# A change to a kernel

A Trainium2 kernel in raw Bass. Each change is traced through the code before it is run; then its result is given, and at the end why.

## The inputs

From the reference program:

~~~python
D_MODEL = 2048
BATCH = 1
SEQ = 256
DEPTH = 2
N_A_LAYERS = DEPTH // 2
N_B_LAYERS = DEPTH - N_A_LAYERS
SSM_WIDTH = D_MODEL // 2
SSM_GROUP = 16
SSM_GROUPS = SSM_WIDTH // SSM_GROUP
SSM_STATE = 64
DT_MIN = 0.001
DT_MAX = 0.1
N_HEADS = 16
HEAD_DIM = 128
N_KV_HEADS = 4
HEADS_PER_KV = N_HEADS // N_KV_HEADS
ATTN_WIDTH = N_HEADS * HEAD_DIM
KV_WIDTH = N_KV_HEADS * HEAD_DIM
N_BRANCH = 3
CMP_BLOCK = 32
CMP_STRIDE = 16
SEL_BLOCK = 64
N_SELECT = 16
WINDOW = 512
Q_BLOCK = 64
B_IN_WIDTH = ATTN_WIDTH * (1 + N_BRANCH) + N_BRANCH * N_HEADS
LN_EPS = 1e-5
DEEPNORM_ALPHA = (2 * DEPTH) ** 0.25
DEEPNORM_BETA = (8 * DEPTH) ** -0.25
MASK_VALUE = -1e30
FORCE_SCORE = 1e6
N_RET_HEADS = D_MODEL // (2 * HEAD_DIM)
N_NA_HEADS = D_MODEL // (2 * HEAD_DIM)
N_DIFF_HEADS = D_MODEL // (2 * HEAD_DIM)
N_X_HEADS = 4
X_HEAD_DIM = 128
N_MEM = 256
GRID_W = 64
NA_WIN_ROWS = 8
NA_WIN_COLS = 16
RET_CHUNK = 128
ATTN_BLOCK = 128
FFN_HIDDEN = -((-8 * D_MODEL) // (3 * 256)) * 256
def setup_inputs(seed=0):
    out = dict(first_inputs(seed))
    for name, value in second_inputs(seed + 1).items():
        if name != "x":
            out[name + "_2"] = value
    return out
def setup_inputs(seed=0):
    import zlib
    import numpy as np
    out = dict(_drawn_inputs(seed))
    spreads = {}
    factors = {'a_lam_re': 64.0,
     'a_lam_im': 48.056,
     'a_log_dt': 50.376,
     'a_b_re': 64.0,
     'a_b_im': 64.0,
     'a_c_re': 64.0,
     'a_c_im': 64.0,
     'a_b_glu': 8.0,
     'cmp_pos_k': 8.0,
     'cmp_pos_v': 8.0,
     'norm_xattn_g_2': 8.0,
     'norm_mem_g_2': 8.0,
     'norm_ffn_g_2': 2.766,
     'ret_out_g_2': 5.851,
     'na_q_g_2': 8.0,
     'na_k_g_2': 8.0,
     'na_rpb_2': 3.428,
     'diff_q_g_2': 7.781,
     'diff_k_g_2': 5.177,
     'lambda_k2_2': 3.317,
     'diff_out_g_2': 5.717,
     'xq_g_2': 8.0,
     'xk_g_2': 8.0}
    for name, (base, spread) in spreads.items():
        noise = np.random.default_rng([zlib.crc32(name.encode()), seed]).standard_normal(out[name].shape)
        drawn = base * np.exp(spread * noise) if base else spread * noise
        out[name] = jnp.asarray(drawn.astype(out[name].dtype))
    for name, factor in factors.items():
        out[name] = (out[name] * factor).astype(out[name].dtype)
    return out
~~~

## The kernel

This version passes the check below. Parts that the changes do not touch are left out, as marked.

~~~python
import math
from itertools import chain as join
from contextlib import ExitStack
import numpy as np
import concourse.bass as bass
from concourse import mybir
F32 = mybir.dt.float32
F32R = mybir.dt.float32r
ALU = mybir.AluOpType
ACT = mybir.ActivationFunctionType
AX_X = mybir.AxisListType.X
P = 128
D = 2048
T = 256
MT = T // P
# ... lines 16 to 24 left out
NH = 16
DH = 128
# ... lines 27 to 31 left out
H8 = 8
# ... lines 33 to 36 left out
XH = 4
# ... lines 38 to 40 left out
DEPTH = 2
ALPHA = (2 * DEPTH) ** 0.25
LN_EPS, RMS_EPS = 1e-5, 1e-6
SCALE = DH ** -0.5
# ... lines 45 to 61 left out
        self.eng, self.sem, self.n = eng, sem, 0
    def add(self, ins):
        ins.then_inc(self.sem, 1)
        self.n += 1
    def settle(self):
        self.eng.wait_ge(self.sem, self.n)
class Dense:
    def __init__(self, plan, src, kt, cols, blocks, chunks, style, iters=1, hidden=False, joined=False):
        self.src, self.kt, self.cols, self.blocks, self.style = src, kt, cols, blocks, style
# ... lines 71 to 93 left out
def program(nc, a, out):
    ctx = ExitStack()
    with ctx:
        def sb(name, *shape, dt=F32):
            return ctx.enter_context(nc.sbuf_tensor(name, list(shape), dt))
        def ps(name, *shape):
            return ctx.enter_context(nc.psum_tensor(name, list(shape), F32))
        def sem(name):
            return ctx.enter_context(nc.semaphore(name))
# ... lines 103 to 119 left out
        mem_kT = sb("mem_kT", P, DEPTH, XH, T)
        mem_v = sb("mem_v", P, DEPTH, MT, XH * DH)
        score = sb("score", P, 2, 512)
        probT = sb("probT", P, 2, 512)
        ident = sb("ident", P, P)
        flip = sb("flip", P, P)
        mean_of = sb("mean_of", P, P)
        causal = sb("causal", P, MT, T)
        earlier = sb("earlier", P, MT, T)
        later = causal
        time_row = earlier[:, 0, :]
# ... lines 131 to 138 left out
        colsA = sb("colsA", P, P)
# ... lines 140 to 143 left out
        lam = sb("lam", P, 8)
# ... lines 145 to 149 left out
        spare = sb("spare", P, KVH * DH)
        vcmp = spare[0:NCMP, :].rearrange("p (g d) -> p g d", g=KVH)
        rpb_pad = sb("rpb_pad", H8 * RPB_R, P)
        mark = sb("mark", P, 1)
        stats = sb("stats", P, MT, 24)
        moments = sb("moments", P, MT, 2)
        mean_sq = sb("mean_sq", P, MT)
# ... lines 157 to 162 stand in the diff
        rpb_dram = nc.dram_tensor("rpb_scratch", [H8 * RPB_R, P], F32, kind="Internal").ap()
        acc = ps("acc", P, 4, 512)
        psA = ps("psA", P, 2, 512)
        psB = ps("psB", P, 512)
        psC = ps("psC", P, 512)
        turn_banks = [psA[:, 0, :], psA[:, 1, :], psB[:, :], psC[:, :]]
        def area(at, *shape):
            n = int(np.prod(shape))
            v = arena[:, at:at + n]
            if len(shape) == 2:
                return v.rearrange("p (a b) -> p a b", a=shape[0])
            if len(shape) == 3:
                return v.rearrange("p (a b c) -> p a b c", a=shape[0], b=shape[1])
            return v
        hs = area(10752, MT, D)
        rowsA, rowsB, rowsC = area(8192, P), area(8320, P), area(8448, P)[0:64, :]
        uT, zT5, glT = (area(2048 * k, 8, T) for k in range(3))
        gT = uT
        s5_sin, s5_cos = ([area(4096 + 1024 * k + 512 * c, 2, T) for k in range(2)] for c in range(2))
        s5_work = [[area(6144 + 2048 * k + 512 * c, 2, T) for c in range(4)] for k in range(2)]
        b_raw, bbar_t = area(6144, 2, 512), area(7168, 512)
        turned_bc = [area(10240, 4, P), spare[:, :].rearrange("p (a b) -> p a b", a=4)]
        wide_bc = mem_v[:, 1].rearrange("p m d -> p (m d)")[:, 0:512].rearrange("p (a b) -> p a b", a=4)
        bbar = score
        c_raw = probT
        ln_rows = area(0, 2, D)
        kcT = area(0, KVH + 1, T)
        vcT = area(1280, KVH + 1, T)
        ksT = area(2560, KVH, T)
        kwT = area(3584, KVH, T)
        v_slc = area(4608, MT, 512)
        v_win = area(5632, MT, 512)
        qT = area(6656, NH // 2, T)
        zT = area(8704, NH // 2, T)
        gate_w = area(8704, FT, NGATE)
        oT = area(10752, NH, T)
        rqT, rkT, rgT = (area(2048 * k, H8, T) for k in range(3))
        rv = area(6144, MT, H8 * DH)
# ... lines 201 to 206 stand in the diff
        silu_g, hid_f, up_left = (ffn_tmp[:, k, :, :] for k in range(3))
        A_RE, A_IM, A_DT, A_D, A_BGLU = 0, 32, 64, 96, 104
        (C_RET, C_NAQ, C_NAK, C_DQ, C_DK, C_DO, C_XQ, C_XK, C_LAM) = (
# ... lines 210 to 234 left out
        sq_ready, mean_ready, hroot_ready, normed = (
            sem("squares_ready"), sem("head_mean_ready"), sem("head_root_ready"), sem("heads_normed"))
        diag_ready, spread_ready = sem("diagonals_ready"), sem("factors_spread")
        scores_ready, biased, max_ready, exp_ready = (
            sem("scores_ready"), sem("scores_biased"), sem("max_ready"), sem("exp_ready"))
# ... lines 240 to 245 stand in the diff
        phase_ready, trig_ready, bu_ready, bu_read = (
            sem("s5_phase_ready"), sem("s5_trig_ready"), sem("s5_bu_ready"), sem("s5_bu_read"))
# ... lines 248 to 281 left out
        kv_mem = [(feat(a["w_xkv_2"][l], 0, XH, joined=False), tok(a["w_xkv_2"][l], 1, 1, 4)) for l in range(DEPTH)]
# ... lines 283 to 290 left out
        for hh in range(2):
            b_q.append(feat(a["b_w_in"][0], 8 * hh, 8, 2))
            b_z.append([feat(a["b_w_in"][0], NH * (r + 1) + 8 * hh, 8, 2, joined=False) for r in range(BRANCHES)])
# ... lines 294 to 303 left out
        def tail(l):
            xq = feat(a["w_xq_2"][l], 0, XH)
# ... lines 306 to 317 left out
        c_q, c_k = feat(a["w_in_c_2"][0], 0, NH, 4), feat(a["w_in_c_2"][0], NH, NH, 4)
# ... lines 319 to 321 left out
        def attn(q, k, K, v, mode, bias=None, gate=None, first=True, last=True, halves=1, **more):
            return dict(q=q, k=k, K=K, v=v, mode=mode, bias=bias, gate=gate, first=first, last=last,
                        halves=halves, **more)
        nsa = []
        for hh in range(2):
            nsa.append([])
            for r in range(BRANCHES):
                part = []
                for h8 in range(NH // 2):
                    h = hh * (NH // 2) + h8
                    g = h // (NH // KVH)
                    gate = gates[:, :, r * NH + h:r * NH + h + 1].rearrange("p m o -> p (m o)")
                    if r == 0:
                        u = attn(qT[:, h8, :], kcmpT[:, g, :], NCMP, lambda t, o, g=g: vcmp[:, g, :], "bias",
                                 cmp_mask[:, :, :], gate)
                    else:
                        kk, vv = ((ksT, v_slc), (kwT, v_win))[r - 1]
                        u = attn(qT[:, h8, :], kk[:, g, :], T,
                                 lambda t, o, g=g, vv=vv: vv[:, t, g * DH:(g + 1) * DH], "bias",
                                 causal[:, :, :], gate, causal=True)
                    u.update(fin="gate", r=r, h=h, h8=h8, output_after=(b_z[hh][r], h8 // 2))
                    if hh == 1 and r == 0 and h8 == 0:
                        u.update(scores_after=b_q[1])
                    part.append(u)
# ... lines 346 to 359 stand in the diff
        groups = units = 0
        for part in (*nsa[0], *nsa[1], na, xat[0], dif, xat[1]):
            for u in part:
                u["n"], u["group"] = units, groups
# ... lines 364 to 383 stand in the diff
                  RMS_FFN[1]: 7}
        STATS_IN_DRAIN = [LN1, LN2, RMS_XA[0], RMS_FFN[0], RMS_MIX[1], RMS_XA[1], RMS_FFN[1]]
# ... lines 386 to 409 left out
        def take_left(act, ph, i, c, dst):
            act.wait_ge(blocks_done, ph.blocks_before(i, c, ph.blocks))
            first = 2 * ph.pair(c)
            act.copy(dst, acc[:, first:first + 2, 0:T]).then_inc(left_out, 1)
# ... lines 414 to 427 left out
        SPLITS = [(src, n, *into(H, L, first, n)) for src, n, H, L, first in (
            (gT, 8, geluH, geluL, 0), (glT, 8, actH, actL, 0), (oT, NH, actH, actL, 0), (rgT, H8, actH, actL, 0),
            (nqT, H8, actH, actL, H8), (xoT, XH, actH, actL, 0), (dqT, NH, actH, actL, 0),
            (xoT, XH, actH, actL, 0))]
# ... lines 432 to 434 left out
        rows = [
# ... lines 436 to 440 left out
            (rowsA[C_NAQ:C_NAQ + 1, :], a["na_q_g_2"]),
# ... lines 442 to 525 left out
        def _(pool):
# ... lines 527 to 645 left out
            pool.dma_start(gate_w, a["b_w_in"][0, :, NH * DH * (1 + BRANCHES):].rearrange(
# ... lines 647 to 654 left out
            chain.add(pool.iota(later[:, :, :], [[-P, MT], [1, T]], base=0, channel_multiplier=-1,
                                allow_small_or_imprecise_dtypes=True))
            chain.settle()
            chain.add(pool.tensor_scalar(earlier[:, :, :], later[:, :, :], -1.0, 0.0, ALU.mult, ALU.max))
            chain.settle()
            pool.tensor_scalar(later[:, :, :], later[:, :, :], 0.0, None, ALU.max).then_inc(lags_made, 1)
# ... lines 661 to 664 left out
            pool.wait_ge(ro_copied, H8)
            for r in range(ROWS):
                for h in range(H8):
                    src = bass.AP(tensor=rpb_dram.tensor,
                                  offset=(h * RPB_R + WIN_R - 1 - r) * P,
                                  ap=[[1, GRID], [P, ROWS], [1, GRID]])
# ... lines 671 to 676 stand in the diff
                for _ in turn_steps(call, src, rms):
                    pass
            def turn_steps(call, src, rms=None):
                for k in range(FT // 2):
                    if rms is not None and k % (FT // 4) == 0:
                        for m in range(MT):
                            pe.wait_ge(scaled[m], 2 * SCALED[rms] - 1 + k // (FT // 4))
# ... lines 684 to 696 left out
            def one_block(ph, i, c, b, turn_call=None, splits=(), hidden_before=None):
                xH, xL = (geluH, geluL) if ph is s5_glu else (hidH, hidL) if ph.hidden else (actH, actL)
# ... lines 699 to 704 left out
                if ph.style == "tok":
# ... lines 706 to 710 left out
                    for t in range(ph.kt):
                        k = b * ph.kt + t
                        for m in range(MT):
                            rows = slice(m * P, (m + 1) * P)
                            for n, (x, w) in enumerate(((xH, high), (xH, low), (xL, high))):
                                ins = pe.matmul(pair[:, m, :], x[:, k, rows], w[:, t, :],
                                                start=k == 0 and n == 0, stop=k == last_k and n == 2)
                elif ph.joined:
                    bank = pair[:, b, :]
                    for t in range(ph.kt):
                        if turn_call is not None and i == 0 and c == 0 and b == 0:
# ... lines 722 to 726 left out
                else:
                    for f in range(ph.cols // P):
                        dst = pair[:, 0, (b + f) * T:(b + f + 1) * T]
                        for t in range(ph.kt):
                            if turn_call is not None and i == 0 and c == 0 and b == 0:
# ... lines 732 to 748 left out
            def head_means(part):
                for t in range(len(part) + 2):
                    yield
                    if t < len(part):
# ... lines 753 to 755 left out
                        if n >= 2:
                            pe.wait_ge(hroot_ready, n - 1)
                        squares = [score[:, n % 2, j * P:(j + 1) * P] for j in range(2 * MT)]
                        if u["wide"]:
                            for m in range(MT):
                                for f in range(2):
                                    ins = pe.matmul(psA[:, n % 2, m:m + 1], squares[f * MT + m],
# ... lines 763 to 779 stand in the diff
                    if t < len(part):
                        u = part[t]
# ... lines 782 to 784 left out
                        if n >= 2:
                            pe.wait_ge(biased, n - 1)
                        for m, at, K in spans(u):
                            ins = pe.matmul(psA[:, n % 2, at:at + K], u["q"][:, m * P:(m + 1) * P],
# ... lines 789 to 791 left out
                    if 0 <= t - 1 < len(part):
# ... lines 793 to 797 left out
                        for m, at, K in spans(u):
                            for kt in range(-(-K // P)):
                                w = min(P, K - kt * P)
                                to = kt * T + (0 if "causal" in u and kt == 1 else m * P)
                                ins = pe.transpose(psB[0:w, to:to + P],
                                                   score[:, n % 2, at + kt * P:at + kt * P + w], ident[:, :])
                        ins.then_inc(probs_turned, 1)
                    if 0 <= t - 2 < len(part):
# ... lines 806 to 813 left out
                        for o in range(u["halves"]):
                            for kt in range(kts):
                                w = min(P, K - kt * P)
                                first = P if "causal" in u and kt == 1 else 0
                                ins = pe.matmul(psC[:, o * T + first:(o + 1) * T], u["v"](kt, o),
                                                probT[0:w, n % 2, kt * T:(kt + 1) * T - first],
# ... lines 820 to 830 left out
            pe.transpose(psA[:, 0, 0:P], rowsA[:, :], ident[:, :])
            pe.transpose(psA[:, 1, 0:P], rowsB[:, :], ident[:, :])
            pe.transpose(psB[:, 0:64], rowsC[:, :], ident[0:64, 0:64]).then_inc(cols_turned, 1)
# ... lines 834 to 836 left out
            pe.matmul(psC[:, 0:2], mean_of[:, :], lam[:, 0:2], start=True, stop=True).then_inc(lam_sum, 1)
# ... lines 838 to 913 left out
            for m in range(MT):
                for k in range(FT):
                    for part, (x, w) in enumerate(((actH, gateH), (actH, gateL), (actL, gateH))):
                        ins = pe.matmul(psB[:, m * NGATE:(m + 1) * NGATE], x[:, k, m * P:(m + 1) * P], w[:, k, :],
# ... lines 918 to 920 left out
            pe.matmul(psC[:, 0:KVH * NCMP], w2[:, 0, :], cmp_hid[:, 0, :], start=True, stop=True)\
# ... lines 922 to 924 left out
            for g in range(KVH):
                ins = pe.matmul(psC[0:NCMP, g * DH:(g + 1) * DH], cmp_hid[:, 1, g * NCMP:(g + 1) * NCMP],
# ... lines 927 to 942 left out
            def retention():
                for t in range(H8 + 1):
                    if t < H8:
                        if t >= 2:
                            pe.wait_ge(rs_decayed, t - 1)
                        for m in range(MT):
                            ins = pe.matmul(psA[:, t % 2, m * T:(m + 1) * T], rkT[:, t, m * P:(m + 1) * P],
# ... lines 950 to 952 left out
                    if t >= 1:
# ... lines 954 to 957 left out
                        for m in range(MT):
                            ins = pe.matmul(psC[:, 0:T], rv[:, m, h * DH:(h + 1) * DH],
                                            score[:, h % 2, m * T:(m + 1) * T], start=m == 0, stop=m == MT - 1)
                        ins.then_inc(ro_ready, 1)
            def turn_biases():
                for h in range(H8):
# ... lines 964 to 966 left out
                    pe.matmul(psA[:, h % 2, :], flip[:, :], table[:, h, :], start=True, stop=True)\
                        .then_inc(bias_turned, 1)
# ... lines 969 to 975 stand in the diff
            await_chunks(pe, ab_nv)
            alternate(attend(na), block_steps(ab_rg), [1] * 8)
            dense(ab_out, splits=[S_RET, S_NA])
            def tail_pe(l):
                xq, xo, parts = layers[l]
# ... lines 981 to 987 stand in the diff
                turn(TURN_FFN[l], hs, RMS_FFN[l])
                for k, (ffn_in, ffn_out) in enumerate(parts):
                    dense(ffn_in, TURN_FFN[l] if k == 0 else None)
                    dense(ffn_out, hidden_before=(l * FFN_T + sum(FFN_PARTS[:k])) // 2)
            tail_pe(0)
            turn(TURN_MIX[1], hs, RMS_MIX[1])
# ... lines 994 to 1000 stand in the diff
            tail_pe(1)
        @block.scalar
        def _(act):
            chain = Chain(act, act_step)
            def root_of_mean_square(call, eps):
                act.wait_ge(ms_ready, call + 1)
                act.activation(root[:, :], mean_sq[:, :], ACT.Sqrt, bias=consts[:, eps:eps + 1])\
                    .then_inc(root_ready, 1)
            def rms_rows(call, src):
                root_of_mean_square(call, 0)
                act.wait_ge(rstd_ready, call + 1)
                for k in range(2):
                    cols = slice(k * D // 2, (k + 1) * D // 2)
                    act.activation(hs[:, 1, cols], src[:, 1, cols], ACT.Identity, scale=rstd[:, 1:2])\
# ... lines 1015 to 1018 left out
            def turn_steps(call, gain=None):
                for n in range(8 * call, 8 * call + 8):
                    act.wait_ge(turned, n + 1)
                    for f in range(2):
                        bank = turn_bank(n)[:, f * T:(f + 1) * T]
                        k = 2 * (n - 8 * call) + f
                        scale = 1.0 if gain is None else colsB[:, gain + k:gain + k + 1]
                        act.activation(actH[:, k, :], bank, ACT.Identity, scale=scale).then_inc(turned_h, 1)
                    if n % 2 == 1:
                        yield
            def split(which, ready=None):
                src, n, high, _ = SPLITS[which]
                for k in range(0, n, 4):
                    if ready is not None:
# ... lines 1033 to 1035 left out
            def split_weights(slot, split_slot, number, landings, first):
# ... lines 1037 to 1039 left out
                for k in range(2):
                    cols = slice(k * HALF, (k + 1) * HALF)
                    act.copy(wH[:, split_slot, cols], ring[:, slot, cols]).then_inc(h_made, 1)
            def split_at(n):
                split_weights(n % SLOTS, n % SPLIT_SLOTS, n, 16 * (n // SLOTS + 1), n)
            def one_block(ph, i, c, b, fn):
# ... lines 1046 to 1051 left out
                elif b == ph.blocks - 1 and fn is not None:
# ... lines 1053 to 1064 left out
            def head_roots(part):
                for t in range(len(part) + 2):
# ... lines 1067 to 1075 left out
                    if 0 <= t - 1 < len(part):
                        u = part[t - 1]
# ... lines 1078 to 1086 stand in the diff
            def attend(part):
                for t in range(len(part) + 3):
                    if t < len(part):
                        u = part[t]
                        n = u["n"]
                        act.wait_ge(max_ready, n + 1)
# ... lines 1093 to 1099 stand in the diff
                        u = part[t - 1]
                        n, K = u["n"], u["K"]
# ... lines 1102 to 1106 left out
                        act.copy(probT[0:w, n % 2, 0:size], psB[0:w, 0:size]).then_inc(probT_ready, 1)
# ... lines 1108 to 1110 left out
            def small_numbers():
                act.wait_ge(cols_turned, 1)
                act.copy(colsA[:, :], psA[:, 0, 0:P]).then_inc(cols_copied, 1)
                act.copy(colsB[:, :], psA[:, 1, 0:P]).then_inc(cols_copied, 1)
                act.copy(colsC[:, :], psB[:, 0:64]).then_inc(cols_copied, 1)
                yield
                act.wait_ge(lam_sum, 1)
                act.activation(lam[:, 2:4], psC[:, 0:2], ACT.Exp, scale=float(P)).then_inc(lam_exp, 1)
                act.wait_ge(lg_abs, 1)
                chain.add(act.activation(decay[:, 2, :], decay[:, 2, :], ACT.Exp, scale=-1.0))
                chain.settle()
                act.activation(decay[:, 2, :], decay[:, 2, :], ACT.Ln, bias=consts[:, 3:4]).then_inc(lg_ln, 1)
                chain.add(act.activation(ssm[:, 0, :], colsA[:, A_DT:A_DT + 32], ACT.Exp))
# ... lines 1124 to 1129 left out
                act.activation(ssm[:, 4, :], ssm[:, 3, :], ACT.Sin, scale=TURN).then_inc(s5_trig0, 1)
                chain.add(act.activation(ssm[:, 5, :], ssm[:, 3, :], ACT.Abs))
                chain.settle()
                act.activation(ssm[:, 5, :], ssm[:, 5, :], ACT.Sin, scale=-TURN, bias=consts[:, 2:3])\
# ... lines 1134 to 1142 left out
            def s5_trig(q):
                sin, cos = s5_sin[q % 2], s5_cos[q % 2]
                act.wait_ge(phase_ready, q + 1)
                act.activation(sin, cos, ACT.Sin, scale=TURN).then_inc(trig_ready, 1)
                chain.add(act.activation(cos, cos, ACT.Abs))
                chain.settle()
                act.activation(cos, cos, ACT.Sin, scale=-TURN, bias=consts[:, 2:3]).then_inc(trig_ready, 1)
            def s5_turned(i):
                act.wait_ge(z_turned, i + 1)
                act.copy(turned_bc[i % 2], psB[:, :].rearrange("p (a b) -> p a b", a=4)).then_inc(z_copied, 1)
# ... lines 1153 to 1186 left out
            def glu_gate(i, c, src):
                for f in range(2):
                    ft = 2 * c + f
                    ins = act.activation(glT[:, ft, :], src[:, f, :], ACT.Sigmoid,
                                         bias=colsA[:, A_BGLU + ft:A_BGLU + ft + 1])
# ... lines 1192 to 1203 left out
            act.copy(mark[:, :], consts[:, 0:1]).then_inc(h_made, 2 * len(W1_BLOCKS))
            split_at(W1_BLOCKS.stop)
            for s in range(2):
                act.wait_ge(cmp_bias_ready, s + 1)
                act.activation(cmp_hid[:, s, :], psA[:, s, 0:KVH * NCMP], ACT.Gelu_apprx_tanh,
                               bias=cmp_bias[:, s:s + 1]).then_inc(cmp_hid_ready, 1)
            act.wait_ge(gate_w_landed, 16)
            act.copy(gateH[:, :, :], gate_w).then_inc(gate_h, 1)
# ... lines 1212 to 1219 left out
            def silu_z(k):
                def fn(i, c, src):
                    tile = 4 * i + 2 * c
                    if k > 0:
# ... lines 1224 to 1226 left out
                        else:
                            act.wait_ge(branch_summed, NH * hh + 8 * (r - 1) + tile + 2)
# ... lines 1229 to 1233 left out
            act.wait_ge(branch_summed, 2 * NH)
# ... lines 1235 to 1239 left out
            def decays():
                for h in range(H8):
                    yield
                    act.wait_ge(decay_arg, h + 1)
                    act.activation(table[:, h, :], table[:, h, :], ACT.Exp).then_inc(decay_ready, 1)
# ... lines 1245 to 1247 left out
            blocks = join(block_steps(ab_nq, nqT), block_steps(ab_nk, nkT), block_steps(ab_nv))
            for _ in range(8):
                next(blocks)
            act.wait_ge(ro_copied, H8)
            alternate(head_roots(norm_ret + norm_na), blocks, [1] * 12)
# ... lines 1253 to 1261 left out
            def tail_act(l):
# ... lines 1263 to 1265 left out
                dense(xq, xqT)
                await_chunks(act, xq)
                alternate(head_roots(norm_x[l]))
# ... lines 1269 to 1302 left out
            dense(c_q, dqT)
            blocks = join(block_steps(c_k, dkT), block_steps(c_v))
            alternate(head_roots(norm_c), blocks, [2] * 8 + [1] * 4)
# ... lines 1306 to 1312 stand in the diff
        @block.vector
        def _(dve):
# ... lines 1315 to 1376 left out
            def turn_steps(call, gain=None):
                for n in range(8 * call, 8 * call + 8):
                    dve.wait_ge(turned_h, 2 * n + 2)
                    for f in range(2):
                        bank = turn_bank(n)[:, f * T:(f + 1) * T]
                        k = 2 * (n - 8 * call) + f
                        scale = 1.0 if gain is None else colsB[:, gain + k:gain + k + 1]
                        dve.scalar_tensor_tensor(out=actL[:, k, :], in0=bank, scalar=scale,
# ... lines 1385 to 1400 left out
            def one_block(ph, i, c, b, fn, then=None):
# ... lines 1402 to 1407 left out
                elif b == ph.blocks - 1 and fn is not None:
                    drain_chunk(dve, ph, i, c, fn)
                    if then is not None:
# ... lines 1411 to 1421 left out
                            yield
            def head_norm(part):
# ... lines 1424 to 1447 stand in the diff
                                out=x[:, o, :], in0=x[:, o, :], scalar=colsA[:, u["g"][o]:u["g"][o] + 1],
                                in1=r[:, 0:T], op0=ALU.mult, op1=ALU.mult))
                        chain.settle()
                        dve.tensor_scalar(x, x, 1.0 - LAM_INIT, None, ALU.mult).then_inc(normed, 1)
                    else:
                        x = x.rearrange("p a t -> p (a t)")
                        dve.scalar_tensor_tensor(out=x, in0=x, scalar=colsA[:, u["g"][0]:u["g"][0] + 1],
                                                 in1=r[:, :], op0=ALU.mult, op1=ALU.mult).then_inc(normed, 1)
                    yield
            def attend(part):
                for t in range(len(part) + 3):
                    if 0 <= t - 1 < len(part):
# ... lines 1460 to 1462 left out
                        f = factor[:, n % 2, :]
# ... lines 1464 to 1468 left out
                        if u["gate"] is not None:
                            chain.add(dve.tensor_tensor(f, f, u["gate"], ALU.mult))
# ... lines 1471 to 1475 left out
                        else:
                            ins = dve.tensor_tensor(s, s, f.unsqueeze(2).to_broadcast([P, MT, K]), ALU.mult)
                        ins.then_inc(probs_ready, 1)
                    if t < len(part):
                        u = part[t]
                        n, K = u["n"], u["K"]
                        src = psA[:, n % 2, :].rearrange("p (m k) -> p m k", m=MT)[:, :, 0:K]
# ... lines 1483 to 1485 left out
                            dve.wait_ge(probs_turned, n - 1)
                        if "causal" in u:
# ... lines 1488 to 1501 stand in the diff
                            for m, at, K in spans(u):
                                ins = dve.tensor_reduce(neg_max[:, n % 2, m:m + 1], score[:, n % 2, at:at + K], AX_X,
# ... lines 1504 to 1514 stand in the diff
                        u = part[t - 3]
                        dve.wait_ge(o_ready, u["n"] + 1)
                        if u["fin"] == "gate":
                            await_chunk(dve, *u["output_after"])
                            dst = oT[:, u["h"], :] if u["r"] == 0 else zT[:, u["h8"], :]
                            ins = dve.tensor_tensor(dst, psC[:, 0:T], zT[:, u["h8"], :], ALU.mult)
                        elif u["halves"] == 2:
                            ins = dve.tensor_copy(u["to"], psC[:, :].rearrange("p (o t) -> p o t", o=2))
                        else:
                            ins = dve.tensor_copy(u["to"], psC[:, 0:T])
                        ins.then_inc(o_used, 1)
            def residual(ph, factor_, statistics=True):
                def add(i, c, src):
                    x = xtok[:, :, bass.ts(i * ph.body + c, ph.cols)]
                    if factor_ == 1.0:
                        return dve.tensor_tensor(x, x, src, ALU.add)
                    return dve.scalar_tensor_tensor(out=x, in0=x, scalar=factor_, in1=src, op0=ALU.mult,
                                                    op1=ALU.add)
# ... lines 1533 to 1557 left out
            dve.tensor_copy(rowsA[64:96, :].rearrange("j (h p) -> j h p", h=2),
                            ldt2[64:96, :].unsqueeze(2).to_broadcast([32, 2, STATES])).then_inc(s5_dt, 1)
# ... lines 1560 to 1563 left out
                chain.add(dve.tensor_scalar(ssm[:, out_, :], x, s1, s2, op0, op1))
                chain.settle()
            def V(k):
# ... lines 1567 to 1572 stand in the diff
                dve.tensor_tensor(lam[:, 1:2], colsA[:, C_LAM + 2:C_LAM + 3], colsA[:, C_LAM + 3:C_LAM + 4],
                                  ALU.mult).then_inc(lam_prod, 1)
                yield
                dve.wait_ge(lam_exp, 1)
                chain.add(dve.tensor_tensor(lam[:, 4:5], lam[:, 3:4], lam[:, 2:3], ALU.subtract))
                chain.settle()
                chain.add(dve.tensor_scalar(lam[:, 7:8], lam[:, 4:5], -LAM_INIT, None, ALU.add))
# ... lines 1580 to 1588 left out
                re, im = colsA[:, A_RE:A_RE + 32], colsA[:, A_IM:A_IM + 32]
# ... lines 1590 to 1631 left out
            def s5_bbar():
                def per_state(v):
                    return v.unsqueeze(2).to_broadcast([P, 32, GROUP])
                def wide(v):
# ... lines 1636 to 1746 left out
            dve.wait_ge(branch_summed, 2 * NH)
# ... lines 1748 to 1766 left out
            def retention():
                for t in range(H8 + 1):
# ... lines 1769 to 1777 left out
                    if t >= 1:
                        dve.wait_ge(ro_ready, t)
                        dve.tensor_copy(rqT[:, t - 1, :], psC[:, 0:T]).then_inc(ro_copied, 1)
            def mask_biases():
                for h in range(H8):
                    yield
                    dve.wait_ge(bias_turned, h + 1)
                    dve.tensor_tensor(table[:, h, :].rearrange("p (n c) -> p n c", c=GRID),
                                      psA[:, h % 2, :].rearrange("p (n c) -> p n c", c=GRID),
                                      col_mask[:, :].unsqueeze(1).to_broadcast([P, MT * ROWS, GRID]), ALU.add)\
                        .then_inc(bias_masked, 1)
            blocks = join(keep_steps(ab_nq, nqT), keep_steps(ab_nk, nkT), keep_steps(ab_nv, nv))
            alternate(retention(), blocks, [1] * 8)
            dve.wait_ge(ro_copied, H8)
            alternate(head_norm(norm_ret + norm_na), blocks, [1] * 12)
            alternate(mask_biases(), blocks, [1] * 4)
            dve.wait_ge(bias_masked, H8)
# ... lines 1795 to 1802 left out
            def tail_dve(l):
# ... lines 1804 to 1806 left out
                keep(xq, xqT)
                await_chunks(dve, xq)
                alternate(head_norm(norm_x[l]))
# ... lines 1810 to 1816 left out
                for ffn_in, ffn_out in parts:
# ... lines 1818 to 1842 left out
                    pairs_done += ffn_in.iters
                    residual(ffn_out, 1.0, statistics=ffn_out is parts[-1][1] and l == 0)
# ... lines 1845 to 1859 stand in the diff
N_CONST = 27
_IN = ['x', 'a_w_in', 'a_lam_re', 'a_lam_im', 'a_log_dt', 'a_b_re', 'a_b_im', 'a_c_re', 'a_c_im', 'a_d',
# ... lines 1862 to 1881 left out
~~~

## The check

Each version is built for the chip and then run in the instruction-level simulator with its race detector on. The run must end, and the outputs must be finite and agree with the reference within bounds. A version can fail by a data race, a semaphore race, a deadlock, NaN or inf, wrong values, a read of memory that it has not written, or a refusal by the build. The simulator fills memory that was never written with NaN and refuses most reads of bytes that still belong to an earlier tile.

## Change 1, to the kernel above

~~~diff
--- before.py
+++ after.py
@@ -157,6 +157,7 @@
         root = sb("root", P, MT)
         rstd = sb("rstd", P, MT)
         head_rms = sb("head_rms", P, 2, 4)
+        q_factor = sb("q_factor", P, MT * NH)
         neg_max = sb("neg_max", P, 2, MT)
         denom = sb("denom", P, 2, MT)
         factor = sb("factor", P, 2, MT)
@@ -201,6 +202,7 @@
         nqT, nkT, nv = area(12288, H8, T), rkT, rv
         table = area(8192, H8, 2 * T)
         dqT, dkT = area(0, NH, T), area(4096, NH, T)
+        alibi = [area(12288 + 512 * k, MT, T) for k in range(2)]
         dv = area(8192, MT, D)
         xqT = area(0, XH, T)
         xoT = area(1024, XH, T)
@@ -240,6 +242,7 @@
         probs_ready, probs_turned, probT_ready, o_ready, o_used = (
             sem("probs_ready"), sem("probs_turned"), sem("probT_ready"), sem("o_ready"), sem("o_used"))
         branch_summed = sem("branch_summed")
+        lags_summed, alibi_ready = sem("lags_summed"), sem("alibi_ready")
         s5_dt, s5_exp, s5_frac0, s5_trig0 = sem("s5_dt"), sem("s5_theta"), sem("s5_frac0"), sem("s5_trig0")
         bbar_ready, c_signed = sem("s5_bbar_ready"), sem("s5_c_signed")
         z_written, z_turned, z_copied = sem("s5_z_written"), sem("s5_z_turned"), sem("s5_z_copied")
@@ -346,14 +349,14 @@
                 nsa[hh].append(part)
         nsa_units = [u for half in nsa for part in half for u in part]
         na = [attn(nqT[:, h, :], nkT[:, h, :], T, lambda t, o, h=h: nv[:, t, h * DH:(h + 1) * DH], "bias",
-                   table[:, h, :].rearrange("p (q k) -> p q k", q=MT), fin="copy", to=nqT[:, h, :])
+                   table[:, h, :].rearrange("p (q k) -> p q k", q=MT), fin="copy", to=nqT[:, h, :], q_head=h)
               for h in range(H8)]
         xat = [[attn(xqT[:, h, :], mem_kT[:, l, h, :], T,
                      lambda t, o, h=h, l=l: mem_v[:, l, t, h * DH:(h + 1) * DH], "plain",
-                     fin="copy", to=xoT[:, h, :]) for h in range(XH)] for l in range(DEPTH)]
+                     fin="copy", to=xoT[:, h, :], q_head=h) for h in range(XH)] for l in range(DEPTH)]
         dif = [attn(dqT[:, 2 * h + c, :], dkT[:, 2 * h + c, :], T,
-                    lambda t, o, h=h: dv[:, t, h * T + o * DH:h * T + (o + 1) * DH], "alibi",
-                    bias=2.0 ** (-8.0 * (h + 1) / H8), gate=lam[:, 7:8].to_broadcast([P, MT]) if c else None,
+                    lambda t, o, h=h: dv[:, t, h * T + o * DH:h * T + (o + 1) * DH], "bias",
+                    bias=alibi[h % 2], q_head=2 * h + c, alibi_head=h, gate=lam[:, 7:8].to_broadcast([P, MT]) if c else None,
                     first=c == 0, last=c == 1, halves=2, fin="copy", to=dqT[:, 2 * h:2 * h + 2, :],
                     values_after=(c_v, h // 2))
                for h in range(H8) for c in range(2)]
@@ -364,20 +367,26 @@
                 units += 1
                 groups += u["last"]
         def pairs(v, n, g):
-            return [dict(x=v[:, k:k + 2, :], g=[g, g], wide=False) for k in range(0, n, 2)]
+            return [dict(x=v[:, k:k + 2, :], g=[g, g], wide=False, rows=False) for k in range(0, n, 2)]
+        def q_pairs(v, n, means=(psA[:, 0, :], psA[:, 1, :])):
+            return [dict(x=v[:, k:k + 2, :], wide=False, rows=True, factor=q_factor[:, MT * k:MT * (k + 2)],
+                         means=means) for k in range(0, n, 2)]
         norm_mem = [u for l in range(DEPTH) for u in pairs(mem_kT[:, l], XH, C_XK + l)]
         norm_ret = pairs(rqT, H8, C_RET)
-        norm_na = pairs(nqT, H8, C_NAQ) + pairs(nkT, H8, C_NAK)
-        norm_x = [pairs(xqT, XH, C_XQ + l) for l in range(DEPTH)]
-        norm_c = pairs(dqT, NH, C_DQ) + pairs(dkT, NH, C_DK)
+        norm_na = q_pairs(nqT, H8) + pairs(nkT, H8, C_NAK)
+        norm_x = [q_pairs(xqT, XH, (psB, psC)) for l in range(DEPTH)]
+        norm_c = q_pairs(dqT, NH) + pairs(dkT, NH, C_DK)
         norm_na[0]["after"], norm_na[H8 // 2]["after"] = ab_nq, ab_nk
         norm_c[0]["after"], norm_c[NH // 2]["after"] = c_q, c_k
-        norm_do = [dict(x=dqT[:, k:k + 2, :], g=[C_DO, C_DO + 1], wide=True) for k in range(0, NH, 2)]
-        n = 0
+        norm_do = [dict(x=dqT[:, k:k + 2, :], g=[C_DO, C_DO + 1], wide=True, rows=False) for k in range(0, NH, 2)]
+        def mean_bank(u):
+            return u["means"][u["n"] % 2] if u["rows"] else psA[:, u["n"] % 2, :]
+        n = spreads = 0
         for part in (norm_mem, norm_ret, norm_na, norm_x[0], norm_c, norm_do, norm_x[1]):
             for u in part:
-                u["n"] = n
+                u["n"], u["s"] = n, spreads
                 n += 1
+                spreads += not u["rows"]
         TURN_X, TURN_MEM, TURN_LN1, TURN_MIX, TURN_XA, TURN_FFN = 0, (1, 2), 3, (4, 7), (5, 8), (6, 9)
         RMS_MEM, LN1, LN2, RMS_MIX, RMS_XA, RMS_FFN = 0, 1, 2, (3, 6), (4, 7), (5, 8)
         SCALED = {RMS_MEM: 1, RMS_MIX[0]: 2, RMS_XA[0]: 3, RMS_FFN[0]: 4, RMS_MIX[1]: 5, RMS_XA[1]: 6,
@@ -671,6 +680,12 @@
                     q = r % 2
                     dst = table[GRID * q:GRID * (q + 1), h, (r // 2) * T:(r // 2 + 1) * T]
                     pool.dma_start(dst.rearrange("p (r c) -> p r c", c=GRID), src).then_inc(bias_landed, 16)
+            pool.wait_ge(lags_summed, 1)
+            for h in range(H8):
+                if h >= 2:
+                    pool.wait_ge(biased, dif[2 * (h - 2) + 1]["n"] + 1)
+                pool.tensor_scalar(alibi[h % 2], later[:, :, :], -2.0 ** (-8.0 * (h + 1) / H8), None, ALU.mult)\
+                    .then_inc(alibi_ready, 1)
         @block.tensor
         def _(pe):
             def turn(call, src, rms=None):
@@ -763,17 +778,17 @@
                                                     mean_of[:, 0:1], start=f == 0, stop=f == 1)
                         else:
                             for j in range(2 * MT):
-                                ins = pe.matmul(psA[:, n % 2, j:j + 1], squares[j], mean_of[:, 0:1],
+                                ins = pe.matmul(mean_bank(u)[:, j:j + 1], squares[j], mean_of[:, 0:1],
                                                 start=True, stop=True)
                         ins.then_inc(mean_ready, 1)
-                    if 0 <= t - 1 < len(part):
+                    if 0 <= t - 1 < len(part) and not part[t - 1]["rows"]:
                         u = part[t - 1]
-                        n = u["n"]
+                        k = u["s"]
                         w = T if u["wide"] else 2 * T
-                        pe.wait_ge(diag_ready, n + 1)
-                        if n >= 2:
-                            pe.wait_ge(normed, n - 1)
-                        pe.matmul((psB, psC)[n % 2][:, 0:w], mean_of[:, :], probT[:, n % 2, 0:w], start=True,
+                        pe.wait_ge(diag_ready, k + 1)
+                        if k >= 2:
+                            pe.wait_ge(normed, k - 1)
+                        pe.matmul((psB, psC)[k % 2][:, 0:w], mean_of[:, :], probT[:, k % 2, 0:w], start=True,
                                   stop=True).then_inc(spread_ready, 1)
             def attend(part):
                 for t in range(len(part) + 3):
@@ -969,7 +984,7 @@
             blocks = join(block_steps(ab_nq), block_steps(ab_nk), block_steps(ab_nv))
             alternate(retention(), blocks, [1] * 8)
             alternate(head_means(norm_ret + norm_na), blocks, [1] * 12)
-            pe.wait_ge(normed, norm_na[-1]["n"] + 1)
+            pe.wait_ge(normed, norm_na[-1]["s"] + 1)
             pe.wait_ge(bias_landed, 16 * ROWS * H8)
             alternate(turn_biases(), blocks, [1] * 4)
             pe.wait_ge(bias_masked, H8)
@@ -981,7 +996,6 @@
                 turn(TURN_XA[l], hs, RMS_XA[l])
                 dense(xq, TURN_XA[l])
                 alternate(head_means(norm_x[l]))
-                pe.wait_ge(normed, norm_x[l][-1]["n"] + 1)
                 alternate(attend(xat[l]))
                 pe.wait_ge(act_l, split_steps(S_X[l] + 1))
                 dense(xo)
@@ -994,7 +1008,7 @@
             dense(c_q, TURN_MIX[1])
             blocks = join(block_steps(c_k), block_steps(c_v))
             alternate(head_means(norm_c), blocks, [2] * 8 + [1] * 4)
-            pe.wait_ge(normed, norm_c[-1]["n"] + 1)
+            pe.wait_ge(normed, norm_c[-1]["s"] + 1)
             alternate(attend(dif), blocks, [1] * 12)
             alternate(head_means(norm_do))
             dense(c_out, splits=[S_DIF])
@@ -1078,9 +1092,13 @@
                         n = u["n"]
                         w = MT if u["wide"] else 2 * MT
                         act.wait_ge(mean_ready, n + 1)
-                        if n >= 2:
-                            act.wait_ge(diag_ready, n - 1)
-                        act.activation(head_rms[:, n % 2, 0:w], psA[:, n % 2, 0:w], ACT.Sqrt,
+                        if u["rows"]:
+                            rms = u["factor"]
+                        else:
+                            rms = head_rms[:, u["s"] % 2, 0:w]
+                            if u["s"] >= 2:
+                                act.wait_ge(diag_ready, u["s"] - 1)
+                        act.activation(rms, mean_bank(u)[:, 0:w], ACT.Sqrt,
                                        bias=consts[:, 0:1], scale=0.5 if u["wide"] else 1.0)\
                             .then_inc(hroot_ready, 1)
                     yield
@@ -1093,7 +1111,6 @@
                         for m, at, K in spans(u):
                             s = score[:, n % 2, at:at + K]
                             act.activation(s, s, ACT.Exp, bias=neg_max[:, n % 2, m:m + 1],
-                                           scale=SCALE if u["mode"] == "alibi" else 1.0,
                                            accum_out=denom[:, n % 2, m:m + 1]).then_inc(exp_ready, 1)
                     yield
                     if 0 <= t - 1 < len(part):
@@ -1306,7 +1323,7 @@
             alternate(attend(dif), blocks, [1] * 12)
             act.wait_ge(o_used, dif[-1]["group"] + 1)
             alternate(head_roots(norm_do))
-            act.wait_ge(normed, norm_do[-1]["n"] + 1)
+            act.wait_ge(normed, norm_do[-1]["s"] + 1)
             split(S_DIF)
             dense(c_out)
             tail_act(1)
@@ -1424,24 +1441,24 @@
                 for t in range(len(part) + 2):
                     if 0 <= t - 1 < len(part):
                         u = part[t - 1]
-                        n = u["n"]
+                        k = u["s"]
                         w = MT if u["wide"] else 2 * MT
-                        r = head_rms[:, n % 2, 0:w]
-                        dve.wait_ge(hroot_ready, n + 1)
+                        r = u["factor"] if u["rows"] else head_rms[:, k % 2, 0:w]
+                        dve.wait_ge(hroot_ready, u["n"] + 1)
                         chain.add(dve.reciprocal(r, r))
                         chain.settle()
+                    if 0 <= t - 1 < len(part) and not part[t - 1]["rows"]:
                         dve.scalar_tensor_tensor(
-                            out=probT[:, n % 2, 0:w * P].rearrange("p (j t) -> p j t", t=P),
+                            out=probT[:, k % 2, 0:w * P].rearrange("p (j t) -> p j t", t=P),
                             in0=ident[:, :].unsqueeze(1).to_broadcast([P, w, P]), scalar=float(P),
                             in1=r.unsqueeze(2).to_broadcast([P, w, P]), op0=ALU.mult, op1=ALU.mult)\
                             .then_inc(diag_ready, 1)
-                    if t < 2:
+                    if t < 2 or part[t - 2]["rows"]:
                         yield
                         continue
                     u = part[t - 2]
-                    n = u["n"]
-                    x, r = u["x"], (psB, psC)[n % 2]
-                    dve.wait_ge(spread_ready, n + 1)
+                    x, r = u["x"], (psB, psC)[u["s"] % 2]
+                    dve.wait_ge(spread_ready, u["s"] + 1)
                     if u["wide"]:
                         for o in range(2):
                             chain.add(dve.scalar_tensor_tensor(
@@ -1488,14 +1505,19 @@
                             ins = dve.scalar_tensor_tensor(
                                 out=score[:, n % 2, P:2 * T], in0=psA[:, n % 2, P:2 * T], scalar=SCALE,
                                 in1=u["bias"].rearrange("p m k -> p (m k)")[:, P:2 * T], op0=ALU.mult, op1=ALU.add)
+                        elif "q_head" in u:
+                            if "alibi_head" in u:
+                                dve.wait_ge(alibi_ready, u["alibi_head"] + 1)
+                            for m in range(MT):
+                                r = q_factor[:, MT * u["q_head"] + m:MT * u["q_head"] + m + 1]
+                                if u["bias"] is None:
+                                    ins = dve.tensor_scalar(s[:, m, :], src[:, m, :], r, None, ALU.mult)
+                                else:
+                                    ins = dve.scalar_tensor_tensor(out=s[:, m, :], in0=src[:, m, :], scalar=r,
+                                                                   in1=u["bias"][:, m, :], op0=ALU.mult, op1=ALU.add)
                         elif u["mode"] == "bias":
                             ins = dve.scalar_tensor_tensor(out=s, in0=src, scalar=SCALE, in1=u["bias"],
                                                            op0=ALU.mult, op1=ALU.add)
-                        elif u["mode"] == "alibi":
-                            ins = dve.scalar_tensor_tensor(out=s, in0=later[:, :, :], scalar=-u["bias"] / SCALE,
-                                                           in1=src, op0=ALU.mult, op1=ALU.add)
-                        else:
-                            ins = dve.tensor_scalar(s, src, SCALE, None, ALU.mult)
                         ins.then_inc(biased, 1)
                         dve.wait_ge(biased, n + 1)
                         if "causal" in u:
@@ -1504,11 +1526,6 @@
                                                         ALU.max, negate=True)
                         else:
                             ins = dve.tensor_reduce(neg_max[:, n % 2, :], s, AX_X, ALU.max, negate=True)
-                        if u["mode"] == "alibi":
-                            chain.add(ins)
-                            chain.settle()
-                            ins = dve.tensor_scalar(neg_max[:, n % 2, :], neg_max[:, n % 2, :], SCALE, None,
-                                                    ALU.mult)
                         ins.then_inc(max_ready, 1)
                     yield
                     if 0 <= t - 3 < len(part) and part[t - 3]["last"]:
@@ -1567,6 +1584,10 @@
                 return ssm[:, k, :]
             def small_numbers():
                 dve.wait_ge(cols_copied, 3)
+                for k_gain, q_gain, n in ((C_NAK, C_NAQ, 1), (C_DK, C_DQ, 1), (C_XK, C_XQ, 2)):
+                    chain.add(dve.scalar_tensor_tensor(
+                        out=colsA[:, k_gain:k_gain + n], in0=colsA[:, k_gain:k_gain + n], scalar=SCALE,
+                        in1=colsA[:, q_gain:q_gain + n], op0=ALU.mult, op1=ALU.mult))
                 chain.add(dve.tensor_tensor(lam[:, 0:1], colsA[:, C_LAM:C_LAM + 1], colsA[:, C_LAM + 1:C_LAM + 2],
                                             ALU.mult))
                 chain.settle()
@@ -1845,15 +1866,14 @@
             tail_dve(0)
             rms_rows(RMS_MIX[1], xtok)
             turn_out(TURN_MIX[1], G_MIX + 16)
-            chain.add(dve.tensor_tensor(later[:, :, :], later[:, :, :], earlier[:, :, :], ALU.add))
-            chain.settle()
+            dve.tensor_tensor(later[:, :, :], later[:, :, :], earlier[:, :, :], ALU.add).then_inc(lags_summed, 1)
             keep(c_q, dqT)
             blocks = join(keep_steps(c_k, dkT), keep_steps(c_v, dv))
             alternate(head_norm(norm_c), blocks, [2] * 8 + [1] * 4)
             alternate(attend(dif), blocks, [1] * 12)
             dve.wait_ge(o_used, dif[-1]["group"] + 1)
             alternate(head_norm(norm_do))
-            dve.wait_ge(normed, norm_do[-1]["n"] + 1)
+            dve.wait_ge(normed, norm_do[-1]["s"] + 1)
             split(S_DIF)
             residual(c_out, 1.0)
             tail_dve(1)
~~~

### Trace

1. Hunks in order.
 - New SBUF `q_factor` [P, 32] fp32, 128 bytes per partition.
 - `alibi` = two areas of `MT*T` = 512 at arena 12288 and 12800.
 - New semaphores `lags_summed`, `alibi_ready`.
 - `na`, `xat`, `dif` units get `q_head`; `dif` becomes mode "bias" with `alibi[h % 2]`.
 - Norm units get `rows`, `factor`, `means`, and a second number `s` that counts only non-row units.
 - Pool makes eight alibi tables.
 - PE: means go to `mean_bank(u)`, spreads are numbered by `s`, final `normed` waits use `s`, and the one after `norm_x` is dropped.
 - ACT: root goes to `q_factor` or `head_rms[s % 2]`; exp scale dropped; last `normed` wait by `s`.
 - DVE: row units stop after the reciprocal; score scaling by `q_factor`; alibi branches removed; `colsA` gains merged; the lag sum increments `lags_summed`.

2. Numbers. By n: `norm_mem` 0-3, `norm_ret` 4-7, `norm_na` 8-15 (q 8-11, k 12-15), `norm_x[0]` 16-17, `norm_c` 18-33 (q 18-25, k 26-33), `norm_do` 34-41, `norm_x[1]` 42-43. By s: mem 0-3, ret 4-7, na k 8-11, c k 12-19, do 20-27. `normed` increments once per non-row unit: 12 after `norm_na`, 20 after `norm_c`, 28 after `norm_do`. The waits ask `norm_na[-1]["s"] + 1` = 12, `norm_c[-1]["s"] + 1` = 20, and 28. All are reachable and exact. For mem and ret n equals s, so an unseen wait on those would still be right.

3. Slots keyed by s. Is `head_rms[s % 2]` overwritten early? ACT at s=10 waits `diag_ready` 9, meaning unit s=8 has been used by the DVE diagonal. At s=12, the first after eight row units, it asks 11, already met. `probT[k % 2]`: before writing diagonal k, DVE has in an earlier trip waited `spread_ready` for k-2. PE writes `(psB, psC)[k % 2]` after `pe.wait_ge(normed, k - 1)`. Closed.

4. Slots keyed by n. PE overwrites `mean_bank` at n only after `pe.wait_ge(hroot_ready, n - 1)`, so ACT has read unit n-2. `hroot_ready` and `mean_ready` still increment for every unit, rows included. DVE waits `hroot_ready` `u["n"] + 1`. The generators keep `len(part) + 2` trips, and the row path yields, so interleaving with blocks is unchanged. No cycle appears. The waits in front of the ACT squares are left out and not judged.

5. Are the factor columns right? `squares[j]` is head `j // MT`, token block `j % MT`; matmul with `mean_of[:, 0:1]` puts tokens on partitions. Pair k writes `q_factor[:, MT*k:MT*(k+2)]`, so column `MT*(k+o)+m`. The scores read `MT * u["q_head"] + m`, with `lhsT` the m-th block of q, so score partitions are the same tokens. Last `dif`: `q_head` 15, columns 30 and 31, inside 32. Matches.

6. Algebra. The old score was SCALE·Σ q·rq·gq·k·rk·gk. Now gk becomes `gk*SCALE*gq`, and rq is applied as a row factor. `dif`: old `src - slope*lag/SCALE` with exp scale SCALE; new `src*r + (-slope*lag)` with exp scale 1, and the negated maximum is no longer multiplied by SCALE. The Python `-2.0 ** (...)` is the negative of the power. Same value in each case. The NA table stays unscaled, as before.

7. Gains: do any readers precede the merge? The merge sits right behind `dve.wait_ge(cols_copied, 3)`, and the following `chain.settle()` covers the three adds. `norm_mem` reads `C_XK + l` on DVE. Its place relative to `small_numbers` is left out, but it also needs the copied columns, and the only printed DVE wait for them is this one. ACT reads other columns (`A_DT`, `A_BGLU`). `C_XQ` and `C_XK` hold two columns each, as `C_XQ + l` shows.

8. The removed PE wait after `head_means(norm_x[l])`. Could scores start with q unwritten? PE waited for each unit's squares; ACT formed them after `await_chunks(act, xq)`. Thus both halves of `xqT` are written, and nobody rescales them. Could scores overwrite the means? Means are in `psB`, `psC`; scores go to `psA`. The earlier `psA`/`psB`/`psC` turn contents were consumed before actH/actL could feed `dense(xq, ...)`. The first transpose into `psB` comes after the DVE attention stage that produces `probs_ready`; DVE reaches it after `hroot_ready` for both units. The collision warning in the Trainium skill's PSUM page concerns one bank in one quadrant; PE on `psA` with ACT on `psB` or `psC` avoids it.

9. `score` after the same removal: DVE writes it in `attend` only after `hroot_ready` for the last unit, which follows PE's mean matmuls that read the squares. Closed.

10. `q_factor` reuse. ACT rewrites columns 0-7 in `norm_x[0]` after `attend(na)`; there ACT waited `max_ready` for each unit, behind DVE's `dve.wait_ge(biased, n + 1)`, so the reads are over. The same holds for `xat[0]` into `norm_c` and for `dif` into `norm_x[1]`.

11. Two score instructions per unit, one increment on the second. Does the reduce see m=0? The Trainium skill's VectorE page warns of same-engine reads without a semaphore. The wait is on the later of two instructions on the queue that its DMA and PSUM pages call strict FIFO, with the earlier one an equal-sized operation ahead of it. The later write's completion is thus behind the earlier's; the causal neg_max loop has the same shape. No failure follows.

12. Alibi storage 12288..13311. Overlaps `hs` (10752..14847), `oT`, `nqT`; clear of `dqT`, `dkT`, `dv` (ending at 12287). The last `hs` readers are PE in `TURN_MIX[1]`. `lags_summed` is incremented after `turn_out(TURN_MIX[1], ...)`, whose DVE loop waits `turned_h` for every bank, behind ACT's wait on `turned`. PE reads are finished. The next `hs` write is in tail 1: ACT by then waited `max_ready` for every `dif` unit, so DVE's alibi reads are done.

13. Pool trips. h=0,1 write both slots. h=2 waits `biased` for `dif[1]`, the last reader of head 0. h=7 waits `dif[11]`, head 5, same slot 1. DVE waits `alibi_ready` h+1 ahead of each read; h=2's table depends only on head 0, so no deadlock. Slot rewrites are ordered through DVE. All operands are SBUF, legal for Pool. `later` holds the sum by `lags_summed`; no printed line writes it afterwards. The Pool block prints nothing behind this loop for it to hold up.

14. `norm_do`: wide means stay in `psA[n % 2]`, n=34 even, s=20 even; ACT reads the same bank through `mean_bank`. DVE and ACT both wait `o_used` before starting. Consistent.

15. Weighing: no fault was followed to a failure. The riskiest new access is PE's `psA` scores for `xat` without the `normed` wait, closed by `q_pairs(xqT, XH, (psB, psC))` together with the squares wait. Next is Pool's write over `hs`, closed by the `turned_h` wait ahead of `lags_summed`. The remaining risk is a left-out wait on `normed` or `diag_ready` still using n. The forecast is a pass.

Verdict before the run: it passes the check (chance of passing: 87 in 100).

### Result

The version passed the check. It also gave the right result on a Trainium2 chip.

## Why change 1 passed

A near version failed with a data race:

~~~text
PsumBankConflict: PSUM bank conflict (core 0): Activation READ(psA) and the earlier PE WRITE(psA) both use PSUM bank 4, partitions 0-31, and nothing orders them: the earlier instruction is PE instruction #9015 and engine Activation is only synchronized with PE instructions through #9009.
Prior Instruction I-11590 :  PE Matmult out=[dt.float32@psA_set+256:[[1024, 128], [1, 256]]] in=[dt.float32@mem_kT_set:[[2048, 128], [1, 256]], dt.float32@arena_set+128:[[14848, 128], [1, 128]]] start_tensor_calc=True stop_tensor_calc=True tile_size=(128, 128) tile_position=(0, 0)  update:S[scores_ready]++1
[cut]
~~~

From that version to this one:

~~~diff
--- before.py
+++ after.py
@@ -369,15 +369,17 @@
         def pairs(v, n, g):
             return [dict(x=v[:, k:k + 2, :], g=[g, g], wide=False, rows=False) for k in range(0, n, 2)]
-        def q_pairs(v, n):
-            return [dict(x=v[:, k:k + 2, :], wide=False, rows=True, factor=q_factor[:, MT * k:MT * (k + 2)])
-                    for k in range(0, n, 2)]
+        def q_pairs(v, n, means=(psA[:, 0, :], psA[:, 1, :])):
+            return [dict(x=v[:, k:k + 2, :], wide=False, rows=True, factor=q_factor[:, MT * k:MT * (k + 2)],
+                         means=means) for k in range(0, n, 2)]
         norm_mem = [u for l in range(DEPTH) for u in pairs(mem_kT[:, l], XH, C_XK + l)]
         norm_ret = pairs(rqT, H8, C_RET)
         norm_na = q_pairs(nqT, H8) + pairs(nkT, H8, C_NAK)
-        norm_x = [q_pairs(xqT, XH) for l in range(DEPTH)]
+        norm_x = [q_pairs(xqT, XH, (psB, psC)) for l in range(DEPTH)]
         norm_c = q_pairs(dqT, NH) + pairs(dkT, NH, C_DK)
         norm_na[0]["after"], norm_na[H8 // 2]["after"] = ab_nq, ab_nk
         norm_c[0]["after"], norm_c[NH // 2]["after"] = c_q, c_k
         norm_do = [dict(x=dqT[:, k:k + 2, :], g=[C_DO, C_DO + 1], wide=True, rows=False) for k in range(0, NH, 2)]
+        def mean_bank(u):
+            return u["means"][u["n"] % 2] if u["rows"] else psA[:, u["n"] % 2, :]
         n = spreads = 0
         for part in (norm_mem, norm_ret, norm_na, norm_x[0], norm_c, norm_do, norm_x[1]):
@@ -777,5 +779,5 @@
                         else:
                             for j in range(2 * MT):
-                                ins = pe.matmul(psA[:, n % 2, j:j + 1], squares[j], mean_of[:, 0:1],
+                                ins = pe.matmul(mean_bank(u)[:, j:j + 1], squares[j], mean_of[:, 0:1],
                                                 start=True, stop=True)
                         ins.then_inc(mean_ready, 1)
@@ -1097,5 +1099,5 @@
                             if u["s"] >= 2:
                                 act.wait_ge(diag_ready, u["s"] - 1)
-                        act.activation(rms, psA[:, n % 2, 0:w], ACT.Sqrt,
+                        act.activation(rms, mean_bank(u)[:, 0:w], ACT.Sqrt,
                                        bias=consts[:, 0:1], scale=0.5 if u["wide"] else 1.0)\
                             .then_inc(hroot_ready, 1)
~~~

The easiest place to break is the hand-over from `alternate(head_means(norm_x[l]))` to `alternate(attend(xat[l]))`, where the change drops `pe.wait_ge(normed, ...)`. In `head_means`, PE waits for `hroot_ready` only at `n - 1`: at unit 17 that is 16, covering units 0 to 15. PE can therefore start the scores while ACT has yet to read the means of units 16 and 17.

In the near version those means sat in `psA[:, n % 2, :]`. Unit 16 and the first `xat[0]` unit (number 56) both take `psA[:, 0, :]`. The message names an Activation READ of `psA` against a PE write that increments `scores_ready` from `mem_kT` and `arena_set+128`. That write is head 0, m=1. The read is likely the Sqrt `act.activation(rms, ...)`; the message does not print it.

Here `norm_x = [q_pairs(xqT, XH, (psB, psC)) for l in range(DEPTH)]` and `mean_bank(u)` keep the means out of `psA`. PE first writes `psB` in the transposes. They need the DVE's probabilities, which come after both roots. `psC` is written later still. The deciding rule, from the PSUM page and the message, is that two engines on one bank and quadrant must be ordered.

The trace in hindsight. Step 8 decided it: it found the removed wait, the scores going to `psA`, and the means in `psB` and `psC`. It did not count that `hroot_ready` is only known to be 16 there; the near version's run shows the hazard was real.

Step 11 is false where it says "its DMA and PSUM pages call strict FIFO": the DMA page does not say that of the VectorE queue; the PSUM and TensorE pages do. Its claim that the later write completes behind the earlier is an inference. The simulator accepted it, and the chip run gave right values, which does not prove that order in general.

The numbers in steps 2, 3, 10, 12 and 13 recount correctly. Step 8 leaned on a left-out squares wait.

To carry over. When a change removes a wait between two PE phases, check which reads by other engines that wait also covered, and whether the next phase's first write falls in the same PSUM bank.
